# A change to a kernel

A Trainium2 kernel in raw Bass. Each change is traced through the code before it is run; then its result is given, and at the end why.

## The inputs

From the reference program:

~~~python
D_MODEL = 1024
BATCH = 1
SEQ = 1024
DEPTH = 1
DEC_BATCH = 8
DEC_SEQ = 1
PAST_LEN = 2048
PAGE_SIZE = 128
N_HEADS = 4
QK_NOPE = 128
QK_ROPE = 64
V_DIM = 128
Q_RANK = 384
KV_RANK = 256
ATTN_WIDTH = N_HEADS * V_DIM
CONV_WIDTH = D_MODEL - ATTN_WIDTH
CONV_GROUPS = 4
CONV_K = 3
D_MIX = ATTN_WIDTH + CONV_WIDTH
D_IN = Q_RANK + KV_RANK + QK_ROPE + 3 * CONV_WIDTH
PEER_HEADS = 8
PEER_KEYS = 128
PEER_EXPERTS = PEER_KEYS * PEER_KEYS
PEER_DK = 256
PEER_TOPK = 16
PEER_CHUNK = 128
Q_BLOCK = 128
ROPE_THETA = 10000.0
EPS = 1e-6
SM_SCALE = (QK_NOPE + QK_ROPE) ** -0.5
kernel_name = "hymba_mla_shortconv_peer_step"
_drawn_inputs = setup_inputs
def setup_inputs(seed: int = 0) -> dict:
    key = jax.random.key(seed)
    ks = jax.random.split(key, 32)
    n_pages = PAST_LEN // PAGE_SIZE
    in_use = DEC_BATCH * n_pages
    n_pool = in_use + max(1, in_use // 4)
    f32 = jnp.float32
    def nrm(k, shape, scale):
        return jax.random.normal(k, shape, f32) * scale
    def gain(k, shape):
        return 1.0 + 0.02 * jax.random.normal(k, shape, f32)
    page_table = jax.random.permutation(ks[5], n_pool)[:in_use].reshape(DEC_BATCH, n_pages).astype(jnp.int32)
    return {
        "x_prompt": nrm(ks[0], (BATCH, SEQ, D_MODEL), 1.0),
        "x_sample": nrm(ks[1], (DEC_BATCH, DEC_SEQ, D_MODEL), 1.0),
        "cache_ckv": nrm(ks[2], (DEPTH, n_pool, PAGE_SIZE, KV_RANK), 1.0),
        "cache_krope": nrm(ks[3], (DEPTH, n_pool, PAGE_SIZE, QK_ROPE), 1.0),
        "state_conv": nrm(ks[4], (DEPTH, DEC_BATCH, CONV_K - 1, CONV_WIDTH), 1.0),
        "page_table": page_table,
        "g_mix_norm": gain(ks[6], (DEPTH, D_MODEL)),
        "w_in": nrm(ks[7], (DEPTH, D_MODEL, D_IN), D_MODEL ** -0.5),
        "g_q": gain(ks[8], (DEPTH, Q_RANK)),
        "w_uq": nrm(ks[9], (DEPTH, Q_RANK, N_HEADS, QK_NOPE + QK_ROPE), Q_RANK ** -0.5),
        "g_kv": gain(ks[10], (DEPTH, KV_RANK)),
        "w_uk": nrm(ks[11], (DEPTH, KV_RANK, N_HEADS, QK_NOPE), KV_RANK ** -0.5),
        "w_uv": nrm(ks[12], (DEPTH, KV_RANK, N_HEADS, V_DIM), KV_RANK ** -0.5),
        "conv_w": nrm(ks[13], (DEPTH, CONV_K, CONV_WIDTH), CONV_K ** -0.5),
        "g_attn_out": gain(ks[14], (DEPTH, ATTN_WIDTH)),
        "g_conv_out": gain(ks[15], (DEPTH, CONV_WIDTH)),
        "w_o": nrm(ks[16], (DEPTH, D_MIX, D_MODEL), D_MIX ** -0.5),
        "g_ffn_norm": gain(ks[17], (DEPTH, D_MODEL)),
        "w_query": nrm(ks[18], (DEPTH, D_MODEL, PEER_HEADS * PEER_DK), D_MODEL ** -0.5),
        "sub_keys": nrm(ks[19], (DEPTH, 2, PEER_KEYS, PEER_DK // 2), (PEER_DK // 2) ** -0.5),
        "expert_u": nrm(ks[20], (DEPTH, PEER_EXPERTS, D_MODEL), D_MODEL ** -0.5),
        "expert_v": nrm(ks[21], (DEPTH, PEER_EXPERTS, D_MODEL), 0.5),
        "g_final": gain(ks[22], (D_MODEL,)),
    }
def setup_inputs(seed=0):
    import zlib
    import numpy as np
    out = dict(_drawn_inputs(seed))
    spreads = {}
    factors = {'g_q': 2.844,
     'g_attn_out': 30.939,
     'g_conv_out': 24.453,
     'g_final': 22.617,
     'g_ffn_norm': 16.142}
    for name, (base, spread) in spreads.items():
        noise = np.random.default_rng([zlib.crc32(name.encode()), seed]).standard_normal(out[name].shape)
        drawn = base * np.exp(spread * noise) if base else spread * noise
        out[name] = __import__('jax').numpy.asarray(drawn.astype(out[name].dtype))
    for name, factor in factors.items():
        out[name] = (out[name] * factor).astype(out[name].dtype)
    return out
~~~

## The kernel

This version passes the check below. Parts that the changes do not touch are left out, as marked.

~~~python
from collections import namedtuple
from contextlib import ExitStack
import concourse.bass as bass
from concourse import mybir
F32 = mybir.dt.float32
U32 = mybir.dt.uint32
I32 = mybir.dt.int32
ALU = mybir.AluOpType
ACT = mybir.ActivationFunctionType
AX = mybir.AxisListType
P = 128
D = 1024
DC = D // P
SEQ = 1024
TILES = SEQ // P
SB = 8
# ... lines 17 to 19 left out
H = 4
NOPE = 128
ROPE = 64
QR = 384
KV = 256
CW = 512
D_IN = QR + KV + ROPE + 3 * CW
PH = 8
KEYS = 128
TOPK = 16
SLOTS = PH * TOPK
EPS = 1e-6
SCALE = float(NOPE + ROPE) ** -0.5
# ... lines 33 to 43 left out
G = 4
GROUPS = SLOTS // G
RING = 2 * G
# ... lines 47 to 85 stand in the diff
        def sb(name, shape, dt=F32):
            return ctx.enter_context(nc.sbuf_tensor(name, shape, dt))
        on = namedtuple("Events", EVENTS)(*[ctx.enter_context(nc.semaphore(n)) for n in EVENTS])
# ... lines 89 to 93 left out
        F = [ctx.enter_context(nc.psum_tensor(f"front{i}", [P, 512], F32)) for i in range(6)]
        ident = sb("ident", [P, P])
        ones = sb("ones", [P, P])
        rot = sb("rot", [ROPE, ROPE])
        low_keys = sb("low_keys", [P, 512])
# ... lines 99 to 109 left out
        ckv_rows = sb("ckv_rows", [P, TILES, KV])
        ckvT = sb("ckvT", [P, 2, SEQ])
        krT = sb("krT", [ROPE, SEQ])
# ... lines 113 to 116 left out
        pick_cur = sb("pick_cur", [P, SLOTS], U32)
        pick_next = sb("pick_next", [P, SLOTS], U32)
        gate_cur = sb("gate_cur", [P, SLOTS])
        gate_next = sb("gate_next", [P, SLOTS])
        dots = sb("dots", [P, SLOTS])
        gelu = sb("gelu", [P, SLOTS])
        wgt = sb("wgt", [P, SLOTS])
# ... lines 124 to 132 left out
        q_ro = sb("q_ro", [ROPE, H, P])
# ... lines 134 to 147 left out
        picked_ab = sb("picked_ab", [P, 2, PH, TOPK])
        W = [work[:, k * D:(k + 1) * D] for k in range(5)]
        y_t = W[3]
        zb = W[0][:, 512:1024].rearrange("p (c t) -> p c t", c=4)
# ... lines 152 to 158 stand in the diff
        mix_raw, o_lat = mo[:, 0, :], mo[:, 1, :]
        cand = mo[:, :, :].rearrange("p a b -> p (a b)")
        prompt_keys = [ckv_rows[:, :, :], ckvT[:, :, :].rearrange("p c (n r) -> p (c n) r", r=KV)]
# ... lines 162 to 176 left out
        q_lat = all_rows[:, D:2 * D].rearrange("p (c h t) -> p c h t", c=2, h=H)
        q_lat_s = all_rows[:, 3 * 512:3 * 512 + 2 * H * SB].rearrange("p (c h t) -> p c h t", c=2, h=H)
        def small_col(n, w=1, rows=P):
            return small[0:rows, n:n + w]
        (C_SS, C_MS, C_Y, C_T, C_SS2, C_MS2, C_Y2, C_T2, C_SS3, C_MS3, C_Y3, C_T3, C_MAX, C_NMAX,
         C_L, C_RL) = range(16)
        C_PM, C_GM, C_PL, C_PLS, C_LIM = 16, 20, 24, 28, 32
        C_GS, C_GR = 40, 48
        def after(eng, sem, value):
            if isinstance(value, int) and value <= 0:
                return
            eng.wait_ge(sem, value)
        def waited(eng):
            eng.nop(nofuse=True)
        class Own:
            def __init__(self, eng, sem, base):
                self.eng, self.sem, self.base, self.n = eng, sem, base, 0
            def __call__(self, ins, held=False):
                self.n += 1
                ins.then_inc(self.sem, 1)
# ... lines 197 to 204 stand in the diff
            def load_x(f, T, row=0):
                after(sp, on.x1_kept, f)
                waited(sp)
                src = a["x_prompt"][0, bass.ds(row, P), :] if T == P else a["x_sample"].rearrange("b s d -> (b s) d")
# ... lines 209 to 220 left out
            def load_rope(f, T, row=0):
                after(sp, on.q_roped, f)
                waited(sp)
                sp.dma_start(cos_t[:, 0:T], a["c_rope"][0, :, bass.ds(row, T)]).then_inc(on.rope_loaded, 16)
                sp.dma_start(sin_t[:, 0:T], a["c_rope"][1, :, bass.ds(row, T)]).then_inc(on.rope_loaded, 16)
            def load_w(f, k):
                after(sp, on.w_used, f * PIECES + k - WR + 1)
# ... lines 228 to 234 stand in the diff
                    if k == 2:
                        load_rope(f, T, row)
# ... lines 237 to 247 left out
            sp.dma_start(stage_sub.rearrange("p (c n) -> p c n", c=2),
                         a["sub_keys"][0].rearrange("c k d -> k c d")).then_inc(on.sub_loaded, 16)
            sp.dma_start(low_keys[:], a["c_low"].partition_broadcast(P)).then_inc(on.gains_loaded, 16)
            sp.dma_start(g_ffn[:], a["g_ffn_norm"][0].partition_broadcast(P)).then_inc(on.gains_loaded, 16)
# ... lines 252 to 258 stand in the diff
                                     max_val=a["cache_ckv"].shape[1] - 1)
                for dst, src in what:
                    sp.dma_start(dst, a[src][0, bass.ds(page, 1)].rearrange("a k r -> k (a r)"))\
# ... lines 262 to 277 left out
            for b in range(1, SB):
                if b >= 2:
                    sp.wait_ge(on.page_pv, b - 1)
                for n in range(NPAGES):
# ... lines 282 to 288 stand in the diff
                if t == XN2_PLACE:
                    sp.wait_ge(on.u_free, TILES * SLOTS + RING)
                sp.dma_start(SPREAD[t], a["scratch"][t].partition_broadcast(P)).then_inc(on.srow_loaded, 16)
            sp.wait_ge(on.kv_stored, (TILES + 1) * 2 * 16)
# ... lines 293 to 295 left out
        def _(pe):
# ... lines 297 to 313 left out
            def proj_lat(f, T):
                xT = W[4]
                pe.wait_ge(on.xn_kept, f + 1)
                for k in range(3):
                    w = weights(f, k)
                    for m in range(2 * k, min(2 * k + 2, 5)):
                        dst = F[2][:, m * T:(m + 1) * T] if m < 3 else F[3][:, (m - 3) * T:(m - 2) * T]
# ... lines 321 to 324 left out
            def latent_norm(f, T):
# ... lines 326 to 334 left out
            def kv_rows(f, T):
# ... lines 336 to 357 left out
            def q_proj(f, T):
# ... lines 359 to 370 left out
            def q_latent(f, T):
# ... lines 372 to 382 left out
            def head_start(f, h):
# ... lines 384 to 386 left out
                    pe.wait_ge(on.q_roped, f + 1)
                    pe.wait_ge(on.kv_cols_kept, f + 1)
# ... lines 389 to 416 stand in the diff
                pe.wait_ge(on.zb_kept, f + 1)
# ... lines 418 to 423 left out
            def mix_norm(f, T):
# ... lines 425 to 429 left out
            def mix_out(f, T):
                pe.wait_ge(on.mix_normed, f + 1)
                for j in range(N_OUT):
                    w = weights(f, N_IN + j)
                    dst = F[2 + j // 2][0:T, (j % 2) * 256:(j % 2) * 256 + 256]
# ... lines 435 to 438 left out
            def ffn_turn(f, T):
# ... lines 440 to 545 left out
            def stage(f, T, name, n):
                if name == "turn":
                    turn_in(f, T)
                elif name == "latent":
                    proj_lat(f, T)
                elif name == "latent_norm":
                    latent_norm(f, T)
                elif name == "kv_rows":
                    kv_rows(f, T)
                elif name == "z_in":
                    z_group(f, T, 3, 3)
                elif name == "z_gate":
                    z_group(f, T, 5, 4)
                elif name == "conv":
                    conv_gate(f, T)
                elif name == "q_proj":
                    q_proj(f, T)
                elif name == "q_latent":
                    q_latent(f, T)
                elif name == "head":
                    if n > 0:
                        head_end(f, n - 1)
                    if n < H:
                        head_start(f, n)
                    if n > 0:
                        head_values(f, n - 1)
                elif name == "pages":
                    pages_stage(f, n)
                elif name == "attn":
                    attn_out(f, T)
                elif name == "mix_norm":
                    mix_norm(f, T)
                elif name == "mix_out":
                    mix_out(f, T)
                elif name == "ffn_turn":
                    ffn_turn(f, T)
                elif name == "query":
                    if n > 0:
                        query_end(f, T, n - 1)
# ... lines 585 to 604 stand in the diff
                for h in range(H):
                    for c in range(2):
                        last = nc.tensor.transpose(acc[:, h // 2, (h % 2) * KV + c * P:(h % 2) * KV + (c + 1) * P],
                                                   stage_uk[:, c * 512 + h * P:c * 512 + (h + 1) * P], ident[:])
                last.then_inc(on.uk_turned, 1)
            def turn_keys():
# ... lines 611 to 620 left out
                pe.wait_ge(on.uq_loaded, 16)
                pe.wait_ge(on.uv_loaded, 16)
# ... lines 623 to 629 stand in the diff
                elif name == "kv_rows":
# ... lines 631 to 637 stand in the diff
            pe.wait_ge(on.acc_free, TILES)
            for half in range(2):
                nc.tensor.matmul(acc[0:SB, half, :], ident[0:SB, 0:SB], x1_next[0:SB, half * 512:half * 512 + 512],
# ... lines 641 to 649 left out
        def _(act):
# ... lines 651 to 653 left out
            def stage(own, f, T, name, n):
# ... lines 655 to 665 left out
                elif name == "kv_rows":
                    act.wait_ge(on.kv_turned, f + 1)
# ... lines 668 to 675 stand in the diff
                        nc.scalar.copy(krT[:, bass.ds(f * P, P)], kr_t[:, 1, :]).then_inc(on.kv_cols_kept, 1)
                        ckv_out, kr_out = out["new_ckv_prompt"][0, 0, bass.ds(f * P, P)], out["new_krope_prompt"][0, 0, bass.ds(f * P, P)]
                    else:
                        nc.scalar.copy(page_s[0:1, 0:1], ones[0:1, 0:1]).then_inc(on.kv_rows_kept, 1)
# ... lines 680 to 701 left out
                elif name == "q_latent":
                    act.wait_ge(on.qlat_projected, f + 1)
                    for c in range(2):
                        last = nc.scalar.copy((q_lat if T == P else q_lat_s)[:, c, :, :], F[3 + c][:, 0:4 * T].rearrange("p (h t) -> p h t", h=H))
# ... lines 706 to 716 stand in the diff
                        nc.scalar.copy(o_lat.rearrange("p (c h t) -> p c h t", c=2, h=H)[:, :, n - 1, :],
                                       F[4][:, 0:2 * P].rearrange("p (c t) -> p c t", c=2)).then_inc(on.olat_kept, 1)
                elif name == "pages":
# ... lines 720 to 741 left out
                elif name == "query":
                    if n > 0:
                        act.wait_ge(on.key_scores_made, f * PH + n)
                        after(act, on.top_keys_done, f * PH + n - 1)
                        nc.scalar.copy(keys_s[0:T].rearrange("p c k -> p (c k)"), F[1][0:T, 0:2 * KEYS])\
                            .then_inc(on.key_scores_kept, 1)
# ... lines 748 to 756 stand in the diff
            def diag_group(it, g):
                act.wait_ge(on.w_made, it * GROUPS + g + 1)
                act.wait_ge(on.v_free, RING + it * SLOTS + (g - 1) * G)
                for s in range(g * G, (g + 1) * G):
                    nc.scalar.activation(diag[:, s % RING, :], ident2[:], ACT.Copy, scale=wgt[:, s:s + 1]).then_inc(on.diag_made, 1)
# ... lines 762 to 768 stand in the diff
                nc.scalar.activation(total, total, ACT.Square, accum_out=small_col(C_SS3, 1, T)).then_inc(on.acc_free, 1)
            def scale_start(own, it, T):
                act.wait_ge(on.y_ms, it + 1)
                rsqrt_start(own, small_col(C_Y3, 1, T), small_col(C_MS3, 1, T)).then_inc(on.y_rs, 1)
            def store(it, T):
                act.wait_ge(on.y_made, it + 1)
                dst = out["y_prompt"][0, bass.ds(it * P, P)] if T == P else out["y_sample"].rearrange("b s d -> (b s) d")
                act.dma_start(dst, y_t[0:T, :]).then_inc(on.y_stored, 16)
            def lead(it):
                gelu_group(it, 0)
# ... lines 779 to 815 stand in the diff
        @block.vector
        def _(dve):
# ... lines 818 to 844 left out
            def latents(own, f, T):
# ... lines 846 to 858 left out
                for c in range(5):
                    dst = W[1][:, c * T:(c + 1) * T] if c < 3 else ck_t[:, c - 3, 0:T]
# ... lines 861 to 871 left out
            def conv(own, f, T):
# ... lines 873 to 883 left out
            def q_rope(own, f, T):
# ... lines 885 to 892 left out
                v.tensor_tensor(q_ro[:, :, 0:T], q_ro[:, :, 0:T], t, ALU.add).then_inc(on.q_roped, 1)
            def head_start(own, f, h):
                n = f * H + h
                if h == 0:
# ... lines 897 to 916 stand in the diff
                    dve.wait_ge(on.s_new_made, 1)
# ... lines 918 to 951 left out
            def mix_norm(own, f, T):
# ... lines 953 to 962 left out
            def mix_out(own, f, T):
# ... lines 964 to 970 left out
            def ffn_norm(own, f, T):
# ... lines 972 to 991 left out
            def query(own, f, T, h):
# ... lines 993 to 997 left out
                dve.wait_ge(on.top_keys_done, f * PH + h + 1)
                grid = [T, TOPK, TOPK]
                scores = cand[0:T, h * 256:(h + 1) * 256]
                own(v.tensor_tensor(scores.rearrange("p (a b) -> p a b", a=TOPK), sv[0:T, h, 0, :].unsqueeze(2).to_broadcast(grid),
# ... lines 1002 to 1016 stand in the diff
                own(v.tensor_copy(pos_f[0:T, :, hs], pos_ab[0:T, :, hs]))
                for c in range(2):
                    own(v.tensor_tensor(hit[0:T], pos_f[0:T, c, hs].unsqueeze(3).to_broadcast(grid),
# ... lines 1020 to 1043 stand in the diff
                elif name == "turn":
                    keep_turned(f, T)
                elif name == "latent":
                    square_latents(f, T)
                elif name == "latent_norm":
                    latents(own, f, T)
                elif name == "z_gate":
                    conv_in(own, f, T)
                elif name == "conv":
                    conv(own, f, T)
                elif name == "q_latent":
                    q_rope(own, f, T)
                elif name == "head":
                    if n > 0:
                        head_end(own, f, n - 1)
                    if n < H:
                        head_start(own, f, n)
                elif name == "pages":
                    pages_stage(own, n)
                elif name == "attn":
                    square_mix(f, T)
                elif name == "mix_norm":
                    mix_norm(own, f, T)
                elif name == "mix_out":
                    mix_out(own, f, T)
                elif name == "ffn_norm":
                    ffn_norm(own, f, T)
                elif name == "ffn_turn":
                    keep_ffn_turned(f, T)
                elif name == "query":
# ... lines 1074 to 1107 stand in the diff
                mean(small_col(C_MS3, 1, T), small_col(C_SS3, 1, T), D).then_inc(on.y_ms, 1)
            def finalize(own, it, T):
                dve.wait_ge(on.y_ms, it + 1)
                dve.wait_ge(on.y_rs, it + 1)
                sharpen(own, small_col(C_MS3, 1, T), small_col(C_Y3, 1, T), small_col(C_T3, 1, T))
# ... lines 1113 to 1162 stand in the diff
                    dve.wait_ge(on.vec_kept, 1)
                elif name == "latent":
                    dve.wait_ge(on.uk_turned, 1)
# ... lines 1166 to 1168 left out
                elif name == "z_in":
                    dve.wait_ge(on.sub_turned, 1)
                    own(v.tensor_copy(sub_keysT[:].rearrange("p c k -> p (c k)"), acc[:, 0, 0:2 * KEYS]))
                    dve.wait_ge(on.state_turned, 1)
# ... lines 1173 to 1188 stand in the diff
                v.tensor_tensor_reduce(u_ring[:, t, :], u_ring[:, t, :], SPREAD[t], 1.0, 0.0, ALU.mult, ALU.add,
                                       dots[:, t:t + 1]).then_inc(on.s_dots, 1)
            dve.wait_ge(on.s_gelu, 1)
            v.tensor_tensor(s_fan[:].rearrange("p a b -> p (a b)")[:, 0:SB * SB:SB + 1], gelu[:, 0:SB], wgt[:, 0:SB], ALU.mult)\
                .then_inc(on.s_weights, 1)
            total_square(TILES, SB)
# ... lines 1195 to 1209 stand in the diff
                    else:
                        pool.wait_ge(on.v_free, it * SLOTS + s + 1)
# ... lines 1212 to 1224 stand in the diff
            pool.wait_ge(on.u_free, TILES * SLOTS + RING)
            for t in range(SB):
# ... lines 1227 to 1247 left out
    own = np.full((SB, SB), -BIG, f32)
# ... lines 1249 to 1276 left out
~~~

## The check

Each version is built for the chip and then run in the instruction-level simulator with its race detector on. The run must end, and the outputs must be finite and agree with the reference within bounds. A version can fail by a data race, a semaphore race, a deadlock, NaN or inf, wrong values, a read of memory that it has not written, or a refusal by the build. The simulator fills memory that was never written with NaN and refuses most reads of bytes that still belong to an earlier tile. The race detector takes semaphore waits and drains, with what follows from them, as order. Queue order serves between TensorE's matmuls and transposes, except in the row-tile case below; on another engine it does not order a compute instruction's write after an earlier compute instruction's read, whatever the distance. It also counts as data races, when nothing orders them, two engines on one PSUM bank and 32-partition quadrant, reads included; two matmuls from different row tiles of one tiling mode into one bank and quadrant; and two Pool instructions in which different Q7 cores both read or both write the same 16 partitions, the cores being counted from each operand's start partition. A wait on an engine's compute instruction covers its earlier compute instructions. Most reads of SBUF or PSUM bytes last written under another tensor's name are refused, padding included.

## Change 1, to the kernel above

~~~diff
--- before.py
+++ after.py
@@ -47,39 +47,50 @@
 HB = P // 2
 QUARTERS = 4
 QP = NPAGES // QUARTERS
-_FIRST = ["norm", "turn", "latent", "latent_norm", "kv_rows", "z_in", "z_gate", "conv", "q_proj", "q_latent"]
-_LAST = (["attn", "mix_norm", "mix_out", "ffn_norm", "ffn_turn"] + [("query", h) for h in range(PH // 2 + 1)] + [("select", 0)]
-         + [("query", h) for h in range(PH // 2 + 1, PH + 1)] + [("select", 1)])
-STAGES_PROMPT = _FIRST + [("head", h) for h in range(H + 1)] + _LAST
-STAGES_SAMPLE = _FIRST + [("pages", n) for n in range(SB * QUARTERS + QUARTERS)] + _LAST
-def stages_of(T):
-    return [s if isinstance(s, tuple) else (s, 0) for s in (STAGES_PROMPT if T == P else STAGES_SAMPLE)]
-def beside(g, T):
-    stages = stages_of(T)
-    span = GROUPS - 2 if T == P else GROUPS - 1
-    return [s for i, s in enumerate(stages) if i * span // len(stages) == g]
+PARTS = 4
+HP = PH // PARTS
+PG = GROUPS // PARTS
+_FIRST = ["norm", "turn", "latent", "latent_norm", "z_in", "kv_rows", "z_gate", "conv", "q_proj", "q_latent"]
+_MIX = ["attn", "mix_norm", "mix_out", "ffn_norm", "ffn_turn", ("query", 0)]
+_PARTS = [[("query", h + 1) for h in range(p * HP, (p + 1) * HP)] + [("select", p)] for p in range(PARTS)]
+def _named(stages):
+    return [s if isinstance(s, tuple) else (s, 0) for s in stages]
+FRONT = _named(_FIRST + [("head", h) for h in range(H + 1)] + _MIX + _PARTS[0])
+REST = _named(sum(_PARTS[1:], []))
+SAMPLE = _named(_FIRST + [("pages", n) for n in range(SB * QUARTERS + QUARTERS)] + _MIX) + _named(_PARTS[0]) + REST
+def plan(it):
+    if it < TILES - 1:
+        stages = ([(0, P) + s for s in REST] if it == 0 else []) + [(it + 1, P) + s for s in FRONT + REST]
+        span = GROUPS - 2
+    else:
+        stages = [(it + 1, SB) + s for s in SAMPLE]
+        span = GROUPS - 1
+    return [[s for i, s in enumerate(stages) if i * span // len(stages) == g] for g in range(GROUPS)]
+PLAN = [plan(it) for it in range(TILES)]
 LAST = TILES - 1
 def has_pages(stages):
-    return any(name == "pages" for name, n in stages)
+    return any(name == "pages" for f, T, name, n in stages)
 def block_of(s):
     return s % 2
-DVE_FRONT, DVE_PEER, ACT_FRONT, ACT_PEER = 146, 7, 5, 2
-DVE_MOVE = 4
+def long_heads(f):
+    return max(0, f - 4) * H
+def key_blocks(f, half):
+    return min(4, max(0, f + 1 - 4 * half))
 ROW_GMIX, ROW_GQ, ROW_GKV, ROW_GOUT, ROW_CONV, VEC_ROWS = 0, 8, 11, 13, 21, 33
 EVENTS = """
 value_rows_kept values_turned vec_kept uk_kept state_kept vec_loaded consts_ready uk_loaded sub_loaded
-uq_loaded uv_loaded gains_loaded pages_table_loaded vec_turned uk_turned sub_turned zeroed state_loaded
+uq_loaded uv_loaded gains_loaded pages_table_loaded vec_turned uk_turned sub_turned state_loaded
 state_turned x_loaded rope_loaded w_used in_ms in_rs x_scaled x_turned xn_kept lat_kept lat_squared lat_summed
 lat_ms lat_rs cq_normed kv_normed kr_rotated kr_roped kv_turned kv_rows_kept kv_cols_kept kv_stored zin_kept
 z_kept zb_kept conv_done q_projected q_kept qr_rotated q_roped qlat_projected qlat_kept scores_made
 scores_masked max_made exp_made probs_made probs_turned_a probs_turned_b probs_kept_a probs_kept_b pv_made
 olat_kept attn_projected attn_kept mix_squared mix_summed mix_ms mix_rs mix_normed x1_kept ffn_ms ffn_rs
 xn2_made xn2_turned xn2_kept pq_kept key_scores_made key_scores_kept top_keys_done gate_max_made gate_exp_made
-picked picked_moved picks_moved u_free v_free gelu_done w_made diag_made residual_in y_ms y_rs y_made y_stored
+picked picks_moved u_free v_free gelu_done w_made diag_made residual_in y_ms y_rs y_made y_stored
 acc_free score_rows_made score_rows_kept z_tail_turned z_tail_kept conv_stored s_new_made
 s_new_kept page_turned page_kept page_scores_made page_scores_kept page_max_made page_gmax page_gmax_spread
-page_shifted page_exp page_pv srow_stored srow_loaded s_turned s_slots s_dots s_gelu s_weights dve_front
-dve_peer act_front act_peer dve_setup dve_tail
+page_shifted page_exp page_pv srow_stored srow_loaded s_turned s_slots s_dots s_gelu s_weights dve_own
+act_own
 """.split()
 def build(nc, a, out):
     with ExitStack() as ctx:
@@ -152,7 +163,7 @@
         keys_s = W[2][:, 0:2 * KEYS].rearrange("p (c k) -> p c k", c=2)
         pos_f = W[3][:, 4 * SLOTS:6 * SLOTS].rearrange("p (c h k) -> p c h k", c=2, h=PH)
         pos_ab = W[3][:, 6 * SLOTS:8 * SLOTS].bitcast(U32).rearrange("p (c h k) -> p c h k", c=2, h=PH)
-        hit = W[0].rearrange("p (h k a) -> p h k a", h=PH // 2, k=TOPK)
+        hit = W[0][:, 0:HP * TOPK * TOPK].rearrange("p (h k a) -> p h k a", h=HP, k=TOPK)
         top_s = W[3][:, 2 * SLOTS:3 * SLOTS].rearrange("p (h k) -> p h k", h=PH)
         pos_u = W[3][:, 3 * SLOTS:4 * SLOTS].bitcast(U32).rearrange("p (h k) -> p h k", h=PH)
         x1_next, xn2_next = rows_next[:, 0, :], rows_next[:, 1, :]
@@ -197,8 +208,6 @@
                 self.eng.wait_ge(self.sem, self.base + self.n)
                 if held:
                     waited(self.eng)
-            def check(self, count):
-                assert self.n == count, (self.sem, self.n, count)
         block = ctx.enter_context(nc.Block())
         @block.sync
         def _(sp):
@@ -228,7 +237,7 @@
                 n = DC * PIECE_COLS[k]
                 sp.dma_start(w_ring[:, k % WR, 0:n], a["w_pieces"][k, :, 0:n]).then_inc(w_loaded[k % WR], 16)
             def load_tile(f, T):
-                row = sp.snap(f * P)
+                row = f * P
                 load_x(f, T, row)
                 for k in range(PIECES):
                     load_w(f, k)
@@ -252,7 +261,7 @@
             sp.dma_start(g_fin[:], a["g_final"].partition_broadcast(P)).then_inc(on.gains_loaded, 16)
             for k in range(WR, PIECES):
                 load_w(0, k)
-            with sp.Fori(1, TILES) as f:
+            for f in range(1, TILES):
                 load_tile(f, P)
             def load_page(b, n, what):
                 page = sp.value_load(page_table_sb[0:1, b * NPAGES + n:b * NPAGES + n + 1], min_val=0,
@@ -282,7 +291,7 @@
                     load_page(b, n, [(page_rows(b, n), "cache_ckv"), (pages_kr[b % 2][:, n, :], "cache_krope")])
             for k in range(N_IN + WR, PIECES):
                 load_w(TILES, k)
-            sp.wait_ge(on.picked, TILES + 1)
+            sp.wait_ge(on.picked, PARTS * (TILES + 1))
             sp.dma_start(a["scratch"], xn2_next[0:SB, :]).then_inc(on.srow_stored, 16)
             sp.wait_ge(on.srow_stored, 16)
             for t in sorted(range(SB), key=lambda t: t == XN2_PLACE):
@@ -389,28 +398,33 @@
                 else:
                     pe.wait_ge(on.scores_masked, n)
                 for half in range(2):
-                    ks = slice(half * 512, half * 512 + 512)
+                    ks = slice(half * 512, half * 512 + key_blocks(f, half) * P)
+                    if ks.stop == ks.start:
+                        continue
+                    dst = F[half][:, 0:ks.stop - ks.start]
                     for c in range(2):
-                        nc.tensor.matmul(F[half][:, :], q_lat[:, c, h, :], ckvT[:, c, ks], start=(c == 0), stop=False)
-                    last = nc.tensor.matmul(F[half][:, :], q_ro[:, h, :], krT[:, ks], start=False, stop=True)
+                        nc.tensor.matmul(dst, q_lat[:, c, h, :], ckvT[:, c, ks], start=(c == 0), stop=False)
+                    last = nc.tensor.matmul(dst, q_ro[:, h, :], krT[:, ks], start=False, stop=True)
                 last.then_inc(on.scores_made, 1)
             def head_end(f, h):
                 n = f * H + h
                 pe.wait_ge(on.probs_made, n + 1)
-                for j in range(4):
-                    last = nc.tensor.transpose(F[2][:, j * P:(j + 1) * P], W[0][:, j * P:(j + 1) * P], ident[:])
-                last.then_inc(on.probs_turned_a, 1)
-                for j in range(4):
-                    last = nc.tensor.transpose(F[3][:, j * P:(j + 1) * P], W[0][:, (4 + j) * P:(5 + j) * P], ident[:])
-                last.then_inc(on.probs_turned_b, 1)
+                for half in range(2):
+                    for j in range(key_blocks(f, half)):
+                        last = nc.tensor.transpose(F[2 + half][:, j * P:(j + 1) * P], W[0][:, (4 * half + j) * P:(4 * half + j + 1) * P], ident[:])
+                    if key_blocks(f, half):
+                        last.then_inc(on.probs_turned_b if half else on.probs_turned_a, 1)
             def head_values(f, h):
                 n = f * H + h
                 pe.wait_ge(on.probs_kept_a, n + 1)
-                pe.wait_ge(on.probs_kept_b, n + 1)
+                if key_blocks(f, 1):
+                    pe.wait_ge(on.probs_kept_b, long_heads(f) + h + 1)
+                if h:
+                    pe.wait_ge(on.olat_kept, n)
                 for c in range(2):
-                    for j in range(TILES):
+                    for j in range(f + 1):
                         last = nc.tensor.matmul(F[4][:, c * P:(c + 1) * P], ckv_rows[:, j, c * P:(c + 1) * P],
-                                                W[1][:, j * P:(j + 1) * P], start=(j == 0), stop=(j == TILES - 1))
+                                                W[1][:, j * P:(j + 1) * P], start=(j == 0), stop=(j == f))
                 last.then_inc(on.pv_made, 1)
             def attn_out(f, T):
                 pe.wait_ge(on.olat_kept, (f + 1) * H if T == P else TILES * H + SB)
@@ -585,20 +599,19 @@
                     if n < PH:
                         query_start(f, T, n)
             def turn_picks():
-                pe.wait_ge(on.picked, TILES + 1)
+                pe.wait_ge(on.picked, PARTS * (TILES + 1))
                 nc.tensor.transpose(F[0][:, 0:SB], picked_ab[0:SB, 0, :, :].rearrange("p h k -> p (h k)"), ident[0:SB, 0:SB])
                 nc.tensor.transpose(F[0][:, SB:2 * SB], gate_next[0:SB, :], ident[0:SB, 0:SB]).then_inc(on.s_turned, 1)
             def tile(it, T):
-                for g in range(GROUPS):
-                    stages = beside(g, T)
+                for g, stages in enumerate(PLAN[it]):
                     before = 1 if has_pages(stages) else len(stages)
-                    for name, n in stages[:before]:
-                        stage(it + 1, T, name, n)
+                    for s in stages[:before]:
+                        stage(*s)
                     if T != P and g == GROUPS - 1:
                         turn_picks()
                     v_group(it, g)
-                    for name, n in stages[before:]:
-                        stage(it + 1, T, name, n)
+                    for s in stages[before:]:
+                        stage(*s)
             def turn_weights():
                 pe.wait_ge(on.uk_loaded, 16)
                 pe.wait_ge(on.vec_kept, 1)
@@ -623,7 +636,7 @@
             pe.wait_ge(on.consts_ready, 7 * 16)
             pe.wait_ge(on.vec_loaded, 6 * 16)
             nc.tensor.transpose(acc[:, 0, 0:VEC_ROWS], stage_vec, ident[0:VEC_ROWS, 0:VEC_ROWS]).then_inc(on.vec_turned, 1)
-            for name, n in stages_of(P):
+            for name, n in FRONT:
                 stage(0, P, name, n)
                 if name == "latent":
                     turn_weights()
@@ -631,7 +644,7 @@
                     turn_keys()
             pe.wait_ge(on.state_kept, 1)
             residual(0)
-            with pe.Fori(0, TILES - 1) as it:
+            for it in range(TILES - 1):
                 tile(it, P)
                 residual(it + 1)
             tile(TILES - 1, SB)
@@ -668,8 +681,6 @@
                     after(act, on.kv_stored, f * 2 * 16)
                     own(nc.scalar.copy(kv_rows_t[0:T, :], F[2][0:T, 0:KV + ROPE]))
                     if T == P:
-                        if isinstance(f, int):
-                            act.wait_ge(on.zeroed, 3)
                         nc.scalar.copy(ckv_rows[:, bass.ds(f, 1), :].rearrange("p a r -> p (a r)"), F[2][:, 0:KV])\
                             .then_inc(on.kv_rows_kept, 1)
                         nc.scalar.copy(ckvT[:, :, bass.ds(f * P, P)], ck_t[:, :, :])
@@ -706,11 +717,13 @@
                     last.then_inc(on.qlat_kept, 1)
                 elif name == "head":
                     if n > 0:
-                        act.wait_ge(on.probs_turned_b, f * H + n)
-                        nc.scalar.copy(W[1][:, 512:1024], F[3][:, :]).then_inc(on.probs_kept_b, 1)
+                        if key_blocks(f, 1):
+                            act.wait_ge(on.probs_turned_b, long_heads(f) + n)
+                            nc.scalar.copy(W[1][:, 512:(f + 1) * P], F[3][:, 0:key_blocks(f, 1) * P]).then_inc(on.probs_kept_b, 1)
                     if n < H:
                         act.wait_ge(on.max_made, f * H + n + 1)
-                        nc.scalar.activation(W[0], W[0], ACT.Exp, bias=small_col(C_NMAX), scale=SCALE,
+                        keys = W[0][:, 0:(f + 1) * P]
+                        nc.scalar.activation(keys, keys, ACT.Exp, bias=small_col(C_NMAX), scale=SCALE,
                                              accum_out=small_col(C_L)).then_inc(on.exp_made, 1)
                     if n > 0:
                         act.wait_ge(on.pv_made, f * H + n)
@@ -748,9 +761,10 @@
                     if n < PH:
                         act.wait_ge(on.w_used, f * PIECES + N_IN + N_OUT + n + 1)
                         nc.scalar.copy(W[3][:, 0:2 * T], F[0][:, 0:2 * T]).then_inc(on.pq_kept, 1)
-                elif name == "select" and n == 1:
-                    act.wait_ge(on.gate_max_made, f + 1)
-                    nc.scalar.activation(gate_next[0:T, :], gate_next[0:T, :], ACT.Exp).then_inc(on.gate_exp_made, 1)
+                elif name == "select":
+                    act.wait_ge(on.gate_max_made, f * PARTS + n + 1)
+                    gates = gate_next[0:T, n * HP * TOPK:(n + 1) * HP * TOPK]
+                    nc.scalar.activation(gates, gates, ACT.Exp).then_inc(on.gate_exp_made, 1)
             def gelu_group(it, g):
                 act.wait_ge(on.u_free, it * SLOTS + (g + 1) * G + RING)
                 nc.scalar.activation(gelu[:, g * G:(g + 1) * G], dots[:, g * G:(g + 1) * G], ACT.Gelu).then_inc(on.gelu_done, 1)
@@ -762,7 +776,7 @@
             def evacuate(own, it, T):
                 total = acc[0:T].rearrange("p a n -> p (a n)")
                 act.wait_ge(on.v_free, RING + ((it + 1) * SLOTS if T == P else TILES * SLOTS + 1))
-                act.wait_ge(on.picked, it + 2 if T == P else TILES + 1)
+                act.wait_ge(on.picked, PARTS * (min(it + 1, TILES) + 1))
                 act.wait_ge(on.y_stored, (it + 1) * 16)
                 waited(act)
                 own(nc.scalar.copy(y_t[0:T, :], total))
@@ -779,37 +793,30 @@
                 gelu_group(it, 1)
                 diag_group(it, 0)
             def tile(it, T):
-                own = Own(act, on.act_front, (it + 1) * ACT_FRONT)
-                for g in range(GROUPS):
+                for g, stages in enumerate(PLAN[it]):
                     if g and T == P and g + 1 < GROUPS:
                         gelu_group(it, g + 1)
                     if g:
                         diag_group(it, g)
-                    for name, n in beside(g, T):
-                        stage(own, it + 1, T, name, n)
+                    for s in stages:
+                        stage(own, *s)
                     if g and T != P and g + 1 < GROUPS:
                         gelu_group(it, g + 1)
-                if T == P:
-                    own.check(ACT_FRONT)
-                own2 = Own(act, on.act_peer, it * ACT_PEER)
-                evacuate(own2, it, P)
-                scale_start(own2, it, P)
-                own2.check(ACT_PEER)
+                evacuate(own, it, P)
+                scale_start(own, it, P)
                 if T == P:
                     lead(it + 1)
                 store(it, P)
-            own = Own(act, on.act_front, 0)
+            own = Own(act, on.act_own, 0)
             act.wait_ge(on.consts_ready, 7 * 16)
-            for name, n in stages_of(P):
+            for name, n in FRONT:
                 stage(own, 0, P, name, n)
-            own.check(ACT_FRONT)
             lead(0)
-            with act.Fori(0, TILES - 1) as it:
+            for it in range(TILES - 1):
                 tile(it, P)
             tile(TILES - 1, SB)
             act.wait_ge(on.s_dots, SB)
             nc.scalar.activation(gelu[:, 0:SB], dots[:, 0:SB], ACT.Gelu).then_inc(on.s_gelu, 1)
-            own = Own(act, on.act_peer, TILES * ACT_PEER)
             evacuate(own, TILES, SB)
             scale_start(own, TILES, SB)
             store(TILES, SB)
@@ -897,20 +904,24 @@
                     own(v.tensor_copy(small_col(C_LIM), q_limit[:, bass.ds(f, 1)]))
                     own(v.tensor_scalar(small_col(C_LIM + 1), small_col(C_LIM), -512 * BIG, None, ALU.add))
                 dve.wait_ge(on.scores_made, n + 1)
+                keys = W[0][:, 0:(f + 1) * P]
                 for half in range(2):
-                    last = v.scalar_tensor_tensor(out=W[0][:, half * 512:half * 512 + 512], in0=low_keys[:],
-                                                  scalar=small_col(C_LIM + half), in1=F[half][:, :], op0=ALU.add, op1=ALU.min)
+                    w = key_blocks(f, half) * P
+                    if w:
+                        last = v.scalar_tensor_tensor(out=W[0][:, half * 512:half * 512 + w], in0=low_keys[:, 0:w],
+                                                      scalar=small_col(C_LIM + half), in1=F[half][:, 0:w], op0=ALU.add, op1=ALU.min)
                 last.then_inc(on.scores_masked, 1)
                 dve.wait_ge(on.scores_masked, n + 1)
-                own(v.tensor_reduce(small_col(C_MAX), W[0], AX.X, ALU.max))
+                own(v.tensor_reduce(small_col(C_MAX), keys, AX.X, ALU.max))
                 v.tensor_scalar(small_col(C_NMAX), small_col(C_MAX), -SCALE, None, ALU.mult).then_inc(on.max_made, 1)
                 dve.wait_ge(on.exp_made, n + 1)
                 own(v.reciprocal(small_col(C_RL), small_col(C_L)))
-                v.tensor_scalar(W[0], W[0], small_col(C_RL), None, ALU.mult).then_inc(on.probs_made, 1)
+                v.tensor_scalar(keys, keys, small_col(C_RL), None, ALU.mult).then_inc(on.probs_made, 1)
             def head_end(own, f, h):
                 n = f * H + h
+                w = key_blocks(f, 0) * P
                 dve.wait_ge(on.probs_turned_a, n + 1)
-                v.tensor_copy(W[1][:, 0:512], F[2][:, :]).then_inc(on.probs_kept_a, 1)
+                v.tensor_copy(W[1][:, 0:w], F[2][:, 0:w]).then_inc(on.probs_kept_a, 1)
             def pages_stage(own, n):
                 b, q = divmod(n, QUARTERS)
                 if n == 0:
@@ -1002,15 +1013,15 @@
                                     sv[0:T, h, 1, :].unsqueeze(1).to_broadcast(grid), ALU.add), held=True)
                 own(top16(own, top_s[0:T, h, :], scores, pos_u[0:T, h, :]))
             def spread_blocks(dst, src, first, end):
-                pairs = dst[:, :].rearrange("p (q j) -> p q j", j=2)
+                to = dst[:, :].rearrange("p (q j) -> p q j", j=2)
+                by = src[:, :].rearrange("p (q i) -> p q i", i=2)
                 for i in range(2):
                     for j in range(2):
-                        last = v.tensor_copy(pairs[i * HB:(i + 1) * HB, first:end, j],
-                                             src[j * HB:(j + 1) * HB, i * HB + first:i * HB + end])
+                        last = v.tensor_copy(to[i * HB:(i + 1) * HB, first:end, j], by[j * HB:(j + 1) * HB, first:end, i])
                 return last
-            def look_up(own, T, half):
-                hs = slice(half * PH // 2, (half + 1) * PH // 2)
-                grid = [T, PH // 2, TOPK, TOPK]
+            def look_up(own, T, part):
+                hs = slice(part * HP, (part + 1) * HP)
+                grid = [T, HP, TOPK, TOPK]
                 own(v.tensor_copy(si[0:T, hs], si_u[0:T, hs]))
                 own(v.tensor_scalar(pos_ab[0:T, 0, hs], pos_u[0:T, hs], 4, None, ALU.logical_shift_right))
                 own(v.tensor_scalar(pos_ab[0:T, 1, hs], pos_u[0:T, hs], TOPK - 1, None, ALU.bitwise_and))
@@ -1020,24 +1031,30 @@
                                         iota16[0:T].unsqueeze(1).unsqueeze(1).to_broadcast(grid), ALU.is_equal))
                     own(v.tensor_tensor(hit[0:T], hit[0:T], si[0:T, hs, c].unsqueeze(2).to_broadcast(grid), ALU.mult))
                     own(v.tensor_reduce(picked_ab[0:T, c, hs], hit[0:T], AX.X, ALU.add))
-            def select(own, f, T):
-                gates = gate_next[0:T, :].rearrange("p (h k) -> p h k", h=PH)
-                v.tensor_tensor(gates, top_s[0:T], top_s[0:T, :, 0:1].to_broadcast([T, PH, TOPK]), ALU.subtract)\
+            def move_gates(part):
+                return spread_blocks(gate_cur, gate_next, part * HB // PARTS, (part + 1) * HB // PARTS)
+            def move_picks(f, part):
+                after(dve, on.v_free, RING + (f - 1) * SLOTS + (part + 1) * SLOTS // PARTS if f else 0)
+                spread_blocks(pick_cur, pick_next, part * HB // PARTS, (part + 1) * HB // PARTS).then_inc(on.picks_moved, 1)
+            def select(own, f, T, part):
+                hs = slice(part * HP, (part + 1) * HP)
+                gates = gate_next[0:T, :].rearrange("p (h k) -> p h k", h=PH)[:, hs]
+                v.tensor_tensor(gates, top_s[0:T, hs], top_s[0:T, hs, 0:1].to_broadcast([T, HP, TOPK]), ALU.subtract)\
                     .then_inc(on.gate_max_made, 1)
-                look_up(own, T, 1)
-                dve.wait_ge(on.gate_exp_made, f + 1)
-                total = small_col(C_GS, PH, T)
+                look_up(own, T, part)
+                dve.wait_ge(on.gate_exp_made, f * PARTS + part + 1)
+                total = small_col(C_GS, HP, T)
                 own(v.tensor_reduce(total, gates, AX.X, ALU.add))
-                own(v.reciprocal(small_col(C_GR, PH, T), total))
-                own(v.tensor_tensor(gates, gates, small_col(C_GR, PH, T).unsqueeze(2).to_broadcast([T, PH, TOPK]), ALU.mult))
-                dst = pick_next[0:T, :].rearrange("p (h k) -> p h k", h=PH) if T == P else picked_ab[0:T, 0]
-                v.scalar_tensor_tensor(out=dst, in0=picked_ab[0:T, 0], scalar=float(KEYS), in1=picked_ab[0:T, 1],
+                own(v.reciprocal(small_col(C_GR, HP, T), total))
+                own(v.tensor_tensor(gates, gates, small_col(C_GR, HP, T).unsqueeze(2).to_broadcast([T, HP, TOPK]), ALU.mult))
+                dst = (pick_next[0:T, :].rearrange("p (h k) -> p h k", h=PH) if T == P else picked_ab[0:T, 0])[:, hs]
+                v.scalar_tensor_tensor(out=dst, in0=picked_ab[0:T, 0, hs], scalar=float(KEYS), in1=picked_ab[0:T, 1, hs],
                                        op0=ALU.mult, op1=ALU.add).then_inc(on.picked, 1)
-                dve.wait_ge(on.picked, f + 1)
-                if T == P:
-                    if not isinstance(f, int):
-                        dve.wait_ge(on.v_free, f * SLOTS - SLOTS // 2 + RING)
-                    spread_blocks(pick_cur, pick_next, 0, HB // 2).then_inc(on.picked_moved, 1)
+                dve.wait_ge(on.picked, f * PARTS + part + 1)
+                if T == P and (f == 0 or part < PARTS - 1):
+                    assert f == 0 or weighed[0] >= (f - 1) * GROUPS + (part + 1) * PG
+                    own(move_gates(part))
+                    move_picks(f, part)
             def stage(own, f, T, name, n):
                 if name == "norm":
                     norm_in(own, f, T)
@@ -1074,34 +1091,27 @@
                     if n > 0:
                         query(own, f, T, n - 1)
                 elif name == "select":
-                    if n == 0:
-                        look_up(own, T, 0)
-                    else:
-                        select(own, f, T)
+                    select(own, f, T, n)
             def dot_group(it, g, first=0, end=G):
                 for r in range(first, end):
                     slot = (g % 2) * G + r
                     dve.wait_ge(u_loaded[slot], (it * (GROUPS // 2) + g // 2 + 1) * 16)
                     v.tensor_tensor_reduce(u_ring[:, slot, :], u_ring[:, slot, :], xn2_cur[:, block_of(r), :], 1.0, 0.0, ALU.mult, ALU.add,
                                            dots[:, g * G + r:g * G + r + 1]).then_inc(on.u_free, 1)
+            weighed = [0]
             def weigh_group(it, g):
                 dve.wait_ge(on.gelu_done, it * GROUPS + g + 1)
                 s = slice(g * G, (g + 1) * G)
                 v.tensor_tensor(wgt[:, s], gelu[:, s], gate_cur[:, s], ALU.mult).then_inc(on.w_made, 1)
+                weighed[0] = it * GROUPS + g + 1
             def move_on(own, f):
-                if not isinstance(f, int):
-                    dve.wait_ge(on.w_made, f * GROUPS)
-                    dve.wait_ge(on.u_free, f * SLOTS + RING)
-                own(spread_blocks(gate_cur, gate_next, 0, HB))
+                if f:
+                    own(move_gates(PARTS - 1))
                 for i in range(2):
                     for j in range(2):
                         last = v.tensor_copy(xn2_cur[i * HB:(i + 1) * HB, j, :], xn2_next[j * HB:(j + 1) * HB, :])
                         if i or j:
                             own(last)
-            def move_picks(f):
-                if not isinstance(f, int):
-                    dve.wait_ge(on.v_free, f * SLOTS + RING)
-                spread_blocks(pick_cur, pick_next, HB // 2, HB).then_inc(on.picks_moved, 1)
             def total_square(it, T):
                 dve.wait_ge(on.acc_free, it + 1)
                 waited(dve)
@@ -1113,50 +1123,43 @@
                 v.scalar_tensor_tensor(out=y_t[0:T, :], in0=y_t[0:T, :], scalar=small_col(C_Y3, 1, T), in1=g_fin[0:T, :],
                                        op0=ALU.mult, op1=ALU.mult).then_inc(on.y_made, 1)
             def tile(it, T):
-                own = Own(dve, on.dve_front, (it + 1) * DVE_FRONT)
-                for g in range(GROUPS):
-                    stages = beside(g, T)
+                for g, stages in enumerate(PLAN[it]):
                     half = G // 2 if has_pages(stages) else G
                     if g and g + 1 < GROUPS:
                         dot_group(it, g + 1, 0, half)
                     if g:
                         weigh_group(it, g)
                     before = 1 if has_pages(stages) else len(stages)
-                    for name, n in stages[:before]:
-                        stage(own, it + 1, T, name, n)
+                    for s in stages[:before]:
+                        stage(own, *s)
                     if g and g + 1 < GROUPS:
                         dot_group(it, g + 1, half, G)
-                    for name, n in stages[before:]:
-                        stage(own, it + 1, T, name, n)
+                    for s in stages[before:]:
+                        stage(own, *s)
                 if T == P:
-                    own.check(DVE_FRONT)
-                own2 = Own(dve, on.dve_peer, it * DVE_PEER + DVE_MOVE)
-                if T == P:
-                    move_on(own2, it + 1)
+                    move_on(own, it + 1)
                     dot_group(it + 1, 0)
                     total_square(it, P)
                     dot_group(it + 1, 1)
                     weigh_group(it + 1, 0)
-                    finalize(own2, it, P)
-                    move_picks(it + 1)
-                    own2.check(DVE_PEER)
+                    finalize(own, it, P)
+                    move_picks(it + 1, PARTS - 1)
                 else:
                     dve.wait_ge(on.s_turned, 1)
                     v.tensor_copy(s_pick[:], F[0][:, 0:SB]).then_inc(on.s_slots, 1)
-                    own2(v.tensor_copy(wgt[:, 0:SB], F[0][:, SB:2 * SB]))
+                    own(v.tensor_copy(wgt[:, 0:SB], F[0][:, SB:2 * SB]))
                     total_square(it, P)
-                    finalize(own2, it, P)
-            own = Own(dve, on.dve_setup, 0)
+                    finalize(own, it, P)
+            own = Own(dve, on.dve_own, 0)
             own(v.memset(z_ext[:, :, 0:2], 0.0))
             v.memset(s_fan[:], 0.0).then_inc(on.u_free, RING)
             v.memset(gelu[:], 0.0).then_inc(on.v_free, RING)
             v.memset(dots[:], 0.0).then_inc(on.y_stored, 16)
             dve.wait_ge(on.consts_ready, 7 * 16)
-            front = Own(dve, on.dve_front, 0)
-            for name, n in stages_of(P):
+            for name, n in FRONT:
                 if name == "head" and n == 0:
                     dve.wait_ge(on.gains_loaded, 3 * 16)
-                stage(front, 0, P, name, n)
+                stage(own, 0, P, name, n)
                 if name == "norm":
                     dve.wait_ge(on.vec_turned, 1)
                     v.tensor_copy(vec_cols[:], acc[:, 0, 0:VEC_ROWS]).then_inc(on.vec_kept, 1)
@@ -1173,16 +1176,13 @@
                     for k in range(2):
                         last = v.tensor_copy(z_s[:, :, k, :], acc[:, 1, 0:8 * SB].rearrange("p (c b k) -> p c b k", c=4, k=2)[:, :, :, k])
                     last.then_inc(on.state_kept, 1)
-            front.check(DVE_FRONT)
-            move_on(Own(dve, on.dve_peer, 0), 0)
-            move_picks(0)
+            move_on(own, 0)
             dot_group(0, 0)
             dot_group(0, 1)
             weigh_group(0, 0)
-            with dve.Fori(0, TILES - 1) as it:
+            for it in range(TILES - 1):
                 tile(it, P)
             tile(TILES - 1, SB)
-            own = Own(dve, on.dve_tail, 0)
             dve.wait_ge(on.srow_loaded, SB * 16)
             for t in range(SB):
                 dve.wait_ge(u_loaded[t], (TILES * (GROUPS // 2) + 1) * 16)
@@ -1195,15 +1195,12 @@
             finalize(own, TILES, SB)
         @block.gpsimd
         def _(pool):
-            pool.memset(ckv_rows[:], 0.0).then_inc(on.zeroed, 1)
-            pool.memset(ckvT[:], 0.0).then_inc(on.zeroed, 1)
-            pool.memset(krT[:], 0.0).then_inc(on.zeroed, 1)
             def gather(table, ring, slot, loaded, pick):
                 pool.indirect_dma_start(ring[:, slot, :], None, a[table][0],
                                         bass.IndirectOffsetOnAxis(ap=pick, axis=0)).then_inc(loaded[slot], 16)
             def gather_group(it, g, table, ring, loaded):
-                if g * G == SLOTS // 2:
-                    pool.wait_ge(on.picks_moved, it + 1)
+                if g % PG == 0:
+                    pool.wait_ge(on.picks_moved, it * PARTS + g // PG + 1)
                 for s in range(g * G, (g + 1) * G):
                     if table == "expert_u":
                         pool.wait_ge(on.u_free, it * SLOTS + s + 1)
@@ -1212,13 +1209,12 @@
                     waited(pool)
                     gather(table, ring, s % RING, loaded, pick_cur[:, s:s + 1])
             def tile(it):
-                pool.wait_ge(on.picked_moved, it + 1)
                 gather_group(it, 0, "expert_u", u_ring, u_loaded)
                 for g in range(GROUPS):
                     if g + 1 < GROUPS:
                         gather_group(it, g + 1, "expert_u", u_ring, u_loaded)
                     gather_group(it, g, "expert_v", v_ring, v_loaded)
-            with pool.Fori(0, LAST) as it:
+            for it in range(LAST):
                 tile(it)
             tile(LAST)
             pool.wait_ge(on.s_slots, 1)
~~~

### Trace

1. The hunks in order.
- Stage lists: `z_in` now precedes `kv_rows`; selection is cut into `PARTS = 4` parts (`HP = 2`, `PG = 8`); `PLAN[it]` replaces `beside`; events `zeroed`, `picked_moved` and the separate own-semaphores go.
- `hit` shrinks to `W[0][:, 0:512]`; `Own.check` goes.
- SP: Python loop; `picked` waited at 36.
- TensorE heads: scores, transposes and values cover f+1 key blocks; new wait `olat_kept`; `probs_kept_b` counted with `long_heads`.
- TensorE `tile`, `turn_picks`, prologue over `FRONT`.
- ScalarE: `zeroed` wait removed; narrower head copies and Exp; Exp per part on `gate_next`; `evacuate` waits `PARTS * (min(it+1, TILES)+1)`; one `Own`.
- VectorE: narrower head ops; new `spread_blocks` source mapping; `move_gates`, `move_picks`, `select` per part; `move_on` loses waits on `w_made` and `u_free`.
- Pool: memsets removed; `picks_moved` waited every 8 groups.

2. Removed memsets. Are unwritten keys read? Tile f reads `ckvT[:, c, ks]` and `krT[:, ks]` up to (f+1)·128, and `ckv_rows[:, j]` for j ≤ f. For f=0 `ks` is 0:128; for f=5 it is 0:512 and 512:768. The ScalarE copies of `kv_rows` wrote these, and `pe.wait_ge(on.kv_cols_kept, f + 1)` waits on the last copy, covering the earlier ones. `W[1]` is filled to (f+1)·128 by the two copies, the range `head_values` reads.

3. Head counts. `probs_turned_b` rises only for f ≥ 4. At f=4 `long_heads` is 0: ScalarE stage n waits n, and TensorE waits `probs_kept_b` h+1 with h=n-1. At f=7 the base is 12 and the last value 16. The counts match. For f<4 ScalarE no longer signals before the next write of `F[4]`; `pe.wait_ge(on.olat_kept, n)` closes that for h>0. For h=0 the previous tile's `attn_out` wait on `olat_kept` covers that tile's last `o_lat` copy from `F[4]`.

4. The swap of `z_in` and `kv_rows`. VectorE's prologue at `z_in` waits `sub_turned`, which `turn_keys` raises after TensorE's `kv_rows`. `kv_rows` needs VectorE's `latent_norm`, which comes earlier. The waits of `z_group`, `kv_rows` and `turn_keys` are left out.

5. Placement. `FRONT` has 10+5+6+3 = 24 stages, `REST` 9. For it=0 there are 42 stages over span 30. Tile 0's selects 1, 2, 3 have i = 2, 5, 8 and land in groups 1, 3, 5. Tile 1's selects have i = 32, 35, 38, 41: groups 22, 25, 27, 29. For it=1..6 there are 33 stages; selects at i = 23, 26, 29, 32 give groups 20, 23, 26, 29.

6. The assert `weighed[0] >= (f-1)*32 + (part+1)*8` needs weighed group ≥ 8, 16, 24 within the tile. In group g the count is g+1: 23, 26, 28 for it=0 and 21, 24, 27 later. All hold, so the build is not stopped here.

7. `picks_moved`. Tile 0 gives 1 in the prologue and 2, 3, 4 in groups 1, 3, 5. Pool needs 2 for the u gather of group 8, which VectorE first awaits in group 7. Tile f ≥ 1 gives three in `select` and the fourth after `finalize`, so `it*4 + g//8 + 1` matches. In `move_picks(1, 2)` the wait is `v_free` ≥ 8+96: v groups to 23, done before group 27. Part 3 waits 8+128, met by group 31. Pool's v gathers read `pick_cur` before those increments, which orders the overwrite. No cycle appears.

8. `spread_blocks`. Part p reads `src` columns 2q+i for q in 16p..16p+16, that is 32p..32p+32, heads 2p and 2p+1, written by this `select` and followed by `dve.wait_ge(on.picked, ...)`. It writes the same column range of `dst`. Gates and picks use the same mapping, and `block_of(r)` still equals j.

9. Overwrite of `gate_cur`. Does `move_gates` follow the reads in `weigh_group`? The race detector gives VectorE no order of a write after a read by queue order, but a wait on a later compute instruction covers earlier compute instructions. In `select`, the `own` waits and the `picked` wait come after the weighs that step 6 counted, which closes parts 0 to 2.

10. Part 3 in `move_on`. It writes columns 96..128. `weigh_group(it, 31)` reads `gate_cur[:, 124:128]`, and group 30 reads 120:124. With span 30, groups 30 and 31 hold no stage for T == P. The VectorE stream at the end of tile 0 is: select(1,3) in group 29, `dot_group(0, 31)`, `weigh_group(0, 30)`, `weigh_group(0, 31)`, then `own(move_gates(3))`. The waits in that stretch are `u_loaded` and `gelu_done`. `gelu_done` ≥ 32 follows `u_free` ≥ 128+8, so it covers all dots; this closes the removed `u_free` wait for the `xn2_cur` copies. It cannot cover `weigh_group(0, 31)`, issued after it. The passing code had `dve.wait_ge(on.w_made, f * GROUPS)` here; the change removes it, and the first `own` wait comes only after the four copies. The Trainium skill, VectorE: DVE Perf Modes, warns that the drain after an op is no visibility fence between consecutive VectorE ops. The write to `gate_cur[0:64, 96:128:2]` is unordered with the read of column 124.

11. Earlier than that: reads and writes of `gate_next` and the small columns across parts. The subtract writes a fresh column range; the prior reads of it in `move_gates` ended in an `own` wait. `small_col(C_GS, 2)` is rewritten in each part after own waits on its readers. `hit` shares `W[0]`; tile 0's selects in groups 1 to 5 precede tile 1's stages in program order, with own waits at the end of `look_up`.

12. In it=0 ScalarE's query stage of tile 0 writes `W[3][:, 0:2T]`, and tile 1's `norm` starts at i=9, group 6, after select(0,3). Whether the writes into `rows_next` or other shared buffers wait for tile 0's remaining queries lies in lines left out. `move_on(own, 0)` copies `xn2_next` before them; one copy (i=j=0) is covered by the later own waits.

13. `evacuate` waits `picked` ≥ 8 at it=0; tile 0 and tile 1 give 4 each. At it=7 and it=8 it waits 36, the total of nine tiles. SP and `turn_picks` wait the same 36. The sample's selects fall in groups ≤ 30 (60 stages, span 31), before `turn_picks` in group 31.

14. Weighing. Counts, the assert and the key ranges hold on the printed lines, so neither a refusal nor a deadlock is expected. The fault in step 10 does not depend on the schedule: at the end of tile 0, `move_gates(3)` overwrites `gate_cur` right after `weigh_group(0, 31)` reads it, on one engine with no wait covering the read. The forecast is a data race; faults in the omitted lines of steps 4 and 12 remain possible but unshown.

Verdict before the run: it fails with a data race (chance of passing: 7 in 100).

### Result

The version failed with a data race.

~~~text
RaceCondition: Single-core race (core 0)
WRITE(gate_cur) without proper synchronization with prior op READ(gate_cur) which is DVE instruction #891, but this WRITE is only synchronized with DVE instructions through #890.
Prior Instruction I-17876 : DVE TensorTensor wait:S[gelu_done]>=31 out=[dt.float32@wgt_set+120:[[128, 128], [1, 4]]] in=[dt.float32@gelu_set+120:[[128, 128], [1, 4]], dt.float32@gate_cur_set+120:[[128, 128], [1, 4]]] op=AluOpType.mult  update:S[w_made]++1
Current Instruction I-17879 : DVE TensorCopy out=[dt.float32@gate_cur_set+96:[[128, 64], [2, 16]]] in=[dt.float32@gate_next_set+96:[[128, 64], [2, 16]]] 
~~~

## Trying a fix

Step 10 found this fault. The message's read is `weigh_group(0, 30)`, columns 120 to 124, DVE #891, with order reaching only #890; group 31's read is equally open. The repair must restore the `w_made` wait at `f * GROUPS` before `move_gates(PARTS - 1)`.

~~~diff
--- before.py
+++ after.py
@@ -1107,4 +1107,5 @@
             def move_on(own, f):
                 if f:
+                    dve.wait_ge(on.w_made, f * GROUPS)
                     own(move_gates(PARTS - 1))
                 for i in range(2):
~~~

Tiles 0 to f-1 raise `w_made` exactly `f * GROUPS` times before `move_on(own, f)`, so the wait can be met. It covers both late weighs and the earlier dots that read `xn2_cur`. The increments are VectorE's own and already issued, so no deadlock arises. Parts 0 to 2 already follow waits in `select`. The remaining risk is a second fault where tile 0's late queries run beside left-out lines, or in a removed wait elsewhere. Chance of passing: 74 in 100.

The patched version passed the check.

The run confirms the restored wait and shows no second fault; the patched version was not run on a chip. It cures the fault: the copy now follows both weighs. The try's "must restore" is too strong: placed after the `xn2_cur` copies, whose `own(last)` waits cover earlier instructions, `move_gates` would be ordered too. The forecast's risk from left-out lines was a guess.

## Why change 1 failed

The rule comes from the check: outside TensorE, queue order does not order a compute instruction's write after an earlier compute instruction's read. The kernel before the change held `dve.wait_ge(on.w_made, f * GROUPS)` ahead of the gate copy in `move_on`.

Harm on a chip is unsettled: the Trainium skill, VectorE: DVE Perf Modes, reports stale reads after a write, which is the opposite hazard.

The trace in hindsight. Step 10 decided it: right buffer, right copy, right removed wait. It named `weigh_group(0, 31)` and column 124 as the unordered read; the message names group 30, columns 120 to 123, which step 10 listed without noting that it is equally uncovered. Its skill citation concerns a read after a write, the opposite hazard.

Step 13's "60 stages" should read 64: `SAMPLE` has 10+36+6+3+9. The last select still lands in group 63·31//64 = 30.

Steps 4 and 12 rested on left-out lines. The patched version keeps the stage order and plan they questioned, so the check finds no fault there.

To carry over. When a change removes a wait before a compute instruction overwrites a buffer, list every earlier compute instruction's read of those columns, those on the writing engine included unless it is TensorE, and check that some remaining wait or drain reaches, on each reading engine, a compute instruction at or after the last such read.
